# A change to a kernel

A Trainium2 kernel in Tile. Each change is traced through the code before it is run; then its result is given, and at the end why.

## The inputs

From the reference program:

~~~python
D_MODEL = 2048
BATCH = 1
SEQ = 256
DEPTH = 1
SGU_WIDTH = D_MODEL // 2
SGU_CHUNK = 128
SGU_GROUPS = 8
SGU_GROUP_DIM = SGU_WIDTH // SGU_GROUPS
HY_WIDTH = D_MODEL // 2
HY_ORDER = 2
HY_SHORT = 3
HY_EMB = 33
HY_BANDS = (HY_EMB - 1) // 2
HY_FILTER_HIDDEN = 64
HY_DIRS = 2
HY_DECAY_TARGET = 1e-2
HY_FAST_DECAY = 0.3
HY_SLOW_DECAY = 1.5
HY_FILTER_INIT_SCALE = 0.05
N_BRANCHES = 2
D_FF = 4 * D_MODEL
IN_WIDTH = 2 * SGU_WIDTH + (HY_ORDER + 1) * HY_WIDTH + N_BRANCHES * D_MODEL
N_MOD = 6
DEEPNORM_ALPHA = (2.0 * DEPTH) ** 0.25
DEEPNORM_BETA = (8.0 * DEPTH) ** -0.25
LN_EPS = 1e-5
DEPTH_2 = 2
N_MIXERS = 4
WIDTH = D_MODEL
EPS = 1e-6
CONV_WIDTH = 31
HG_HEAD_DIM = 128
HG_HEADS = WIDTH // HG_HEAD_DIM
HG_CHUNK = 64
DA_HEAD_DIM = 128
DA_HEADS = WIDTH // (2 * DA_HEAD_DIM)
DA_V_DIM = 2 * DA_HEAD_DIM
ROPE_THETA = 500000.0
ROPE_DIM = DA_HEAD_DIM // 4
Q_BLOCK = 128
FN_GROUPS = 8
FN_GROUP_DIM = WIDTH // FN_GROUPS
N_CONV = len(range(0, DEPTH_2, N_MIXERS))
def setup_inputs(seed=0):
    out = dict(first_inputs(seed))
    for name, value in second_inputs(seed + 1).items():
        if name != "x":
            out[name + "_2"] = value
    return out
def setup_inputs(seed=0):
    import zlib
    import numpy as np
    out = dict(_drawn_inputs(seed))
    spreads = {}
    factors = {'b_ada': 5.045,
     'b_in': 8.0,
     'sgu_ln_g': 8.0,
     'sgu_ln_b': 41.454,
     'sgu_b': 8.0,
     'hy_conv_b': 8.0,
     'hy_w1': 5.436,
     'hy_b1': 8.0,
     'hy_w2': 4.649,
     'hy_b2': 8.0,
     'hy_freq': 8.0,
     'hy_w3': 4.556,
     'b_o': 5.813,
     'b_m1': 8.0,
     'b_m2': 5.63,
     'conv_norm_2': 3.957,
     'conv_dw_b_2': 2.985,
     'conv_ln_g_2': 5.181,
     'conv_ln_b_2': 5.761,
     'hgrn_o_norm_2': 46.968,
     'hgrn_norm_2': 3.548,
     'hgrn_lb_fwd_2': 3.014,
     'hgrn_lb_bwd_2': 3.115}
    for name, (base, spread) in spreads.items():
        noise = np.random.default_rng([zlib.crc32(name.encode()), seed]).standard_normal(out[name].shape)
        drawn = base * np.exp(spread * noise) if base else spread * noise
        out[name] = __import__('jax').numpy.asarray(drawn.astype(out[name].dtype))
    for name, factor in factors.items():
        out[name] = (out[name] * factor).astype(out[name].dtype)
    return out
~~~

## The kernel

This version passes the check below. Parts that the changes do not touch are left out, as marked.

~~~python
import math
from collections import deque
import numpy as np
import concourse.bacc as bacc
import concourse.bass as bass
import concourse.tile as tile
from concourse import mybir
from concourse.bass_utils import run_bass_kernel_spmd
F32 = mybir.dt.float32
F32R = mybir.dt.float32r
I32 = mybir.dt.int32
U8 = mybir.dt.uint8
AF = mybir.ActivationFunctionType
OP = mybir.AluOpType
AX = mybir.AxisListType
PSUM = bass.MemoryType.PSUM
D = 2048
T = 256
KT = 16
ALPHA = float(2.0 ** 0.25)
TWO_PI = 2.0 * math.pi
C1 = 6.28125
C2 = float(np.float32(np.floor((TWO_PI - C1) * 2 ** 21) / 2 ** 21))
# ... lines 24 to 30 stand in the diff
    ("hgrn_norm", 16), ("lbf0", 16), ("lbf1", 16), ("lbb0", 16), ("lbb1", 16),
    ("o_norm", 1),
]
# ... lines 34 to 42 left out
ZH = [[16 + half * 4 + p * 8 + i for p in (2, 0, 1) for i in range(4)] for half in range(2)]
def spread(main, late, skip=0):
    out = main[:skip]
    main = main[skip:]
# ... lines 47 to 53 left out
def conv_order():
    out = []
    z = 0
    for j in range(16):
        out += [j, 16 + j]
        if ZFIRST <= j and z < 16 - ZTAIL:
            out.append(32 + z)
            z += 1
# ... lines 62 to 69 stand in the diff
        main.append(("w_br", j))
        if j + LEAD < 16:
            main += [("w_in", 40 + j + LEAD), ("w_in", 56 + j + LEAD)]
    main += [("w_o", j) for j in range(14)]
    plan += spread(main, ada[2] + ada[4] + ada[3], 2) + [("w_o", 14), ("w_o", 15)]
    main = []
    for c in range(4):
        main += [("w_m1", c * 16 + j) for j in range(16)]
        if c == 0:
            main = spread(main, ada[5], 2)
# ... lines 80 to 88 left out
class Kernel:
    def __init__(self, nc, tc, A, out):
        self.nc, self.tc, self.A, self.out = nc, tc, A, out
        self.side = deque()
        self.serial = deque()
        self.pre = []
    def col(self, name, j=0, n=1):
        o = OFF[name] + j
        return self.par[:, o:o + n]
    def start_stream(self):
        self.plan = make_plan()
        self.pos = 0
        self.mains = 0
        self.todo = deque(p for p in self.plan if p[0] != "w_ada")
        self.todo_ada = deque(p for p in self.plan if p[0] == "w_ada")
# ... lines 104 to 130 stand in the diff
        nc = self.nc
        src = w[:, half * 8:half * 8 + 8, :]
        t = self.hp.tile([128, 2, 8, 128], F32R, name="wh", tag="wh")
        nc.scalar.activation(t[:, 0], src, AF.Copy)
        nc.vector.tensor_tensor(t[:, 1], src, t[:, 0].bitcast(F32), op=OP.subtract)
        self.prepped.append((name, i, half, t))
# ... lines 137 to 141 left out
    def top_up(self, n):
        while self.mains < n and self.ready:
            self.prep()
    def take(self, name, i, half=0):
# ... lines 146 to 155 left out
    def add(self, gen):
        self.side.append(gen)
        return gen
# ... lines 159 to 174 left out
    def drain(self, gen):
        while gen in self.side:
# ... lines 177 to 183 left out
    def a8(self, pool=None):
        return (pool or self.ap).tile([128, 2048], F32, name="a8", tag="a8")
    def acts(self, n=2, pool=None):
        ts = [self.a8(pool).rearrange("p (k t) -> p k t", t=T) for _ in range(n)]
        return [ts[k // 8][:, k % 8, :] for k in range(8 * n)]
    def acts_r(self, n=2, pool=None):
        ts = [(pool or self.ap).tile([128, 8, T], F32R, name="a8", tag="a8", bufs=NA if pool is None else 2) for _ in range(n)]
        return [t[:, k, :] for t in ts for k in range(8)]
    def split_acts(self, n=2, pool=None):
        return list(zip(self.acts_r(n, pool), self.acts_r(n, pool)))
    def split(self, src, pair, eng=None, first=None):
# ... lines 195 to 200 left out
        (eng or nc.vector).tensor_tensor(lo, src, hi.bitcast(F32), op=OP.subtract)
    def mmt(self):
        return self.pm.tile([128, 512], F32, name="mm", tag="mm")
    def aux(self):
        return self.px.tile([128, 512], F32, name="aux", tag="aux")
    def tmp(self, n=256):
        return (self.tp if n == 256 else self.pa).tile([128, n], F32, name=f"t{n}", tag=f"t{n}", bufs=4)
    def mmk(self, out, w, k, act, start, stop):
        xh, xl = act
        mm = self.nc.tensor.matmul
# ... lines 211 to 213 left out
    def mm8(self, out, w, acts, start=True, stop=True):
        for k in range(8):
            self.mmk(out, w, k, acts[k], start and k == 0, stop and k == 7)
    def slots(self, keys, acts, evac, group=2, hold=0):
        keys = list(keys)
        g = min(group, len(keys))
        if g > 1:
            first = []
            while len(first) < g:
                self.adas()
                key = keys[len(first)]
                first.append((self.mmt(), [self.take(*key, h) for h in range(2)]))
            for k in range(16):
                for ps, w in first:
                    self.mmk(ps[:, :T], w[k // 8], k % 8, acts[k], k == 0, k == 15)
            self.top_up(NWH)
            held = [ps[:, :T] for ps, w in first]
            for i in range(g, g + hold):
                held.append(self.one(keys[i], acts))
            g += hold
            for i, ps in enumerate(held):
                evac(i, ps)
                if not hold:
                    self.tick()
        else:
# ... lines 239 to 247 stand in the diff
        self.adas()
        for half, out, acts in ((0, out0, acts0), (1, out1, acts1)):
            w = self.take(*key, half)
            for f in self.pre:
                f()
            self.pre = []
            self.top_up(NWH - 1)
# ... lines 255 to 291 stand in the diff
        nc = self.nc
        n = st["n"]
        st["n"] += 1
        sq = self.tmp()
        nc.scalar.activation(sq, y, AF.Square)
        new = ((y, sq) if st["mean"] else (sq,))
        if n == 0:
            st["first"] = new
        elif n < 15:
            if n == 1:
                st["acc"] = [self.tp.tile([128, 256], F32, name=f"sa{st['which']}{i}",
                                          tag=f"sa{st['which']}{i}", bufs=1) for i in range(len(new))]
            for i, a in enumerate(new):
                nc.gpsimd.tensor_tensor(st["acc"][i], st["acc"][i] if n > 1 else st["first"][i], a,
                                        op=OP.add)
# ... lines 307 to 314 left out
    def stats_sum(self, st, src, o):
# ... lines 316 to 319 left out
        for i, a in enumerate(src):
            for b in range(2):
                c = 4 * i + 2 * b + o
                self.nc.tensor.matmul(st["st"][:, c:c + 1], a[:, b * 128:b * 128 + 128],
                                      self.ones[:, 0:1], start=True, stop=True)
    def stat_fin(self, st, eps):
        nc = self.nc
# ... lines 327 to 335 stand in the diff
        if mean:
            nc.vector.tensor_tensor(v[:, 8:10], v[:, 4:6], v[:, 4:6], op=OP.mult)
            nc.vector.tensor_tensor(v[:, 10:12], v[:, 6:8], v[:, 8:10], op=OP.subtract)
            nc.vector.tensor_scalar(v[:, 12:14], v[:, 10:12], 0.0, eps, op0=OP.max, op1=OP.add)
        else:
            nc.vector.tensor_scalar(v[:, 12:14], v[:, 4:6], eps, None, op0=OP.add)
# ... lines 342 to 348 stand in the diff
        for i in range(n):
            nc.tensor.matmul(bc[:, i * 128:i * 128 + 128], self.ones, dg[:, i, :], start=True,
                             stop=True)
        return bc
    def run(self):
        nc, tc, A = self.nc, self.tc, self.A
        import contextlib
        with contextlib.ExitStack() as es:
            cp = es.enter_context(tc.tile_pool(name="consts", bufs=1))
            self.wp = es.enter_context(tc.tile_pool(name="wp", bufs=NW))
            self.hp = es.enter_context(tc.tile_pool(name="hp", bufs=NWH))
            self.dp = es.enter_context(tc.tile_pool(name="dp", bufs=1, space=bass.MemoryType.DRAM))
            self.ap = es.enter_context(tc.tile_pool(name="ap", bufs=NA))
            self.tp = es.enter_context(tc.tile_pool(name="tp", bufs=4))
            self.pa = self.tp
            self.pm = es.enter_context(tc.tile_pool(name="pm", bufs=4, space=PSUM))
            self.px = es.enter_context(tc.tile_pool(name="px", bufs=3, space=PSUM))
# ... lines 366 to 386 stand in the diff
                self.phase_a2()
# ... lines 388 to 434 stand in the diff
    def lower_bounds(self):
        nc = self.nc
        L = self.lb
        o = OFF["lbf0"]
        assert OFF["lbf1"] == o + 16 and OFF["lbb0"] == o + 32 and OFF["lbb1"] == o + 48
        tab = self.par[:, o:o + 64].rearrange("p (d r j) -> p d r j", d=2, r=2)
        t0, t1 = tab[:, :, 0, :], tab[:, :, 1, :]
        def v(i):
            return L[:, i, :].rearrange("p (d j) -> p d j", d=2)
        tt = nc.vector.tensor_tensor
        tt(v(0), t0, t1, op=OP.max)
        tt(v(1), t0, v(0), op=OP.subtract)
        tt(v(2), t1, v(0), op=OP.subtract)
        nc.scalar.activation(v(1), v(1), AF.Exp)
        nc.scalar.activation(v(2), v(2), AF.Exp)
        tt(v(3), v(1), v(2), op=OP.add)
        nc.vector.reciprocal(v(4), v(3))
        tt(v(1), v(1), v(4), op=OP.mult)
        tt(v(2), v(2), v(4), op=OP.mult)
        tt(v(3), v(1), v(2), op=OP.add)
        tt(v(6), v(3), v(1), op=OP.subtract)
        nc.vector.tensor_scalar(v(7), v(6), -1.0, 1.0, op0=OP.mult, op1=OP.add)
# ... lines 457 to 545 stand in the diff
        nc.sync.dma_start(wt, self.A["sgwt"].rearrange("p (g q) -> p g q", g=8))
        s = self.A["sgu_b"]
        nc.sync.dma_start(b2, bass.AP(tensor=s.tensor, offset=s.offset, ap=[[0, 128], [128, 8], [1, 128]]))
        self.sgwt, self.sgb2 = wt, b2
        yield
        yield
        for g4 in range(2):
            ps = self.aux()
            nc.tensor.matmul(ps, self.ones, wt[:, g4 * 4:g4 * 4 + 4, :].rearrange("p g q -> p (g q)"),
                             start=True, stop=True)
            for g in range(g4 * 4, g4 * 4 + 4):
                nc.vector.scalar_tensor_tensor(
                    b2[:, g, :], ps[:, (g % 4) * 128:(g % 4) * 128 + 128],
                    self.col("sgu_ln_b", g), b2[:, g, :], op0=OP.mult, op1=OP.add)
            yield
    def phase_a1(self):
        nc, tc = self.nc, self.tc
# ... lines 563 to 569 stand in the diff
            nc.gpsimd.memset(z[:, 0:1], 0.0)
# ... lines 571 to 584 stand in the diff
                return
            def g():
                yield
                pt = self.aux()
                for b in range(2):
                    nc.tensor.transpose(pt[:, b * 128:b * 128 + 128], dst[:, b * 128:b * 128 + 128],
                                        self.ident)
                i = j % 4
                nc.scalar.activation(vx[:, part, :, i * 128:(i + 1) * 128],
                                     pt[:, :T].rearrange("p (b c) -> p b c", b=2), AF.Copy)
            self.add(g())
# ... lines 596 to 604 stand in the diff
            K = load_k(0)
            yield
            yield
            for n in range(2):
                Y = []
                kk, kd0 = K
                for f in range(2):
                    ur, us = self.aux(), self.aux()
# ... lines 613 to 617 left out
                    kd = kd0 if f == 0 else kr
                    y = self.pa.tile([128, 2, 512], F32, name="yy", tag="yy", bufs=2)
# ... lines 620 to 629 left out
                if n == 0:
                    K = load_k(1)
                yield
                if n == 0:
                    for b in range(2):
                        ps = self.aux()
                        s = slice(b * 128, b * 128 + 128)
                        q = 0
                        for f in range(2):
                            for r in range(2):
                                nc.tensor.matmul(ps, self.dft[:, 4 + 2 * r + f, s], Y[f][:, r, :],
                                                 start=q == 0, stop=q == 3)
                                q += 1
                        tt(vt[:, b, :], ps, xt[:, b, :], op=OP.mult)
# ... lines 644 to 649 stand in the diff
                        q = 0
                        for f in range(2):
                            for r in range(2):
                                nc.tensor.matmul(ps[:, :T], Y[f][:, r, s], self.dft[:, 4 + 2 * r + f, :],
                                                 start=q == 0, stop=q == 3)
                                q += 1
                        j = half * 4 + i
                        t = self.tmp()
# ... lines 658 to 671 stand in the diff
            t = self.tmp()
            nc.scalar.activation(t, ps, AF.Gelu, bias=self.col("b_in", 8 + j))
            def g():
                yield
                pt = self.aux()
                for b in range(2):
                    nc.tensor.transpose(pt[:, b * 128:b * 128 + 128], t[:, b * 128:b * 128 + 128],
                                        self.ident)
# ... lines 680 to 696 left out
        self.drain(hy0)
        self.drain(hy1)
# ... lines 699 to 720 left out
        def gates(j):
            gts[j] = self.tmp(512).rearrange("p (a t) -> p a t", a=2)
            for a in range(2):
                ps = self.one(("w_in", 40 + a * 16 + j), h)
                nc.scalar.activation(gts[j][:, a, :], ps, AF.Sigmoid,
                                     bias=self.col("b_in", 40 + a * 16 + j))
# ... lines 727 to 730 left out
        for j in range(16):
            pb = self.mmt()
# ... lines 733 to 747 left out
    def phase_a2(self):
        nc = self.nc
        tt, stt, ts = nc.vector.tensor_tensor, nc.vector.scalar_tensor_tensor, nc.vector.tensor_scalar
        ma = self.ma
        x = self.load_x()
        b1 = self.der[:, 0, :]
# ... lines 754 to 776 left out
    def phase_ff(self):
        nc = self.nc
        tt, stt, ts = nc.vector.tensor_tensor, nc.vector.scalar_tensor_tensor, nc.vector.tensor_scalar
# ... lines 780 to 820 left out
    def phase_conv(self):
        nc = self.nc
        tt, stt, ts = nc.vector.tensor_tensor, nc.vector.scalar_tensor_tensor, nc.vector.tensor_scalar
# ... lines 824 to 848 left out
        zt = [t[:, k, :] for t in [self.pc.tile([128, 8, T], F32, name=f"zt{i}") for i in range(2)] for k in range(8)]
        st2 = self.stats_start(1)
        at = {}
# ... lines 852 to 854 left out
        def ev(i, ps):
            m = order[i]
            part, j = divmod(m, 16)
            rstd = rs()
            if part == 0:
                at[j] = self.pc.tile([128, 256], F32, name="at", tag="at", bufs=2)
# ... lines 861 to 876 left out
        def dw(j):
            v = vp[j % NVP]
            dwc = lambda k: dww[:, k * 16 + j:k * 16 + j + 1]
            acc = cv[j]
# ... lines 881 to 916 left out
        def fin():
            parts = [self.acts_r(1), self.acts_r(1, self.pc)]
            ca.extend(zip(parts[0] + parts[1], self.acts_r(1, self.pc) + self.acts_r(1)))
            yield
            bc = self.stat_fin(st2, 1e-6)
            for k in self.norm_apply(cv, bc):
                nc.scalar.activation(cv[k], cv[k], AF.Silu, bias=cb[:, k:k + 1], scale=cg[:, k:k + 1])
                product(k)
                if k % 2:
                    yield
# ... lines 927 to 938 left out
        self.slots([("conv_out", j) for j in range(16)], ca, evo)
# ... lines 940 to 942 left out
    def rms_late(self, st):
        nc = self.nc
        box = []
# ... lines 946 to 952 stand in the diff
        return get
    def phase_hgrn(self):
        nc = self.nc
        tt, stt, ts = nc.vector.tensor_tensor, nc.vector.scalar_tensor_tensor, nc.vector.tensor_scalar
        gt, gts = nc.gpsimd.tensor_tensor, nc.gpsimd.tensor_scalar
        act = nc.scalar.activation
        x, h, rs = self.x, self.h, self.rs
        mi = self.ap.tile([128, 7, 128], I32, name="a8", tag="a8")
# ... lines 961 to 967 stand in the diff
        def ev(i, ps):
            j, part = divmod(i, 4)
            rstd = rs()
            t = tl([128, 256], f"g{part}", 1 if part else 2)
            tt(t, ps, rstd, op=OP.mult)
# ... lines 973 to 975 left out
        def head(j, u):
            q, af, ab, iv = u
            L, M = self.lb[:, 6, :], self.lb[:, 7, :]
            K = tl([128, 2, 256], "K")
# ... lines 980 to 995 left out
            kd = self.tmp()
# ... lines 997 to 1000 left out
            def gather(m):
                a = K[:]
                src = bass.AP(tensor=a.tensor, offset=a.offset,
# ... lines 1004 to 1085 left out
        self.slots(keys, h, ev, hold=1)
# ... lines 1087 to 1093 left out
        self.slots([("hgrn_in", 64 + j) for j in range(16)], h, evz, group=1)
        self.flush()
        def evo(j, ps):
            t = self.tmp()
            tt(t, ps, x[j], op=OP.add)
            nc.sync.dma_start(self.out[j], t)
        self.slots([("hgrn_out", j) for j in range(16)], oa, evo)
# ... lines 1101 to 1108 stand in the diff
ZTAIL = 6
def slots_of(w):
    K, N = w.shape
    q = K // 2048
    return np.ascontiguousarray(w.reshape(q, 16, 128, N // 128, 128).transpose(3, 0, 2, 1, 4)
                                ).reshape(N // 128 * q, 128, 2048)
def shape_constants():
# ... lines 1116 to 1119 left out
    S = np.sin(ang)
# ... lines 1121 to 1132 left out
    dft = np.stack(rows, 1).astype(np.float32).reshape(128, 9 * 256)
# ... lines 1134 to 1137 left out
    arg = (bands * om).astype(np.float32).astype(np.float64)
    feats = np.concatenate([tl, np.cos(arg), -np.sin(arg)], axis=-1).astype(np.float32)
    lo, hi = math.log(1e-2) / 1.5, math.log(1e-2) / 0.3
    deltas = np.abs(np.linspace(lo, hi, 1024, dtype=np.float32))
    win = np.exp((-tl * deltas).astype(np.float32).astype(np.float64)).astype(np.float32)
    win = np.ascontiguousarray(win.reshape(2, 128, 1024).transpose(1, 0, 2)).reshape(128, 2048)
    i = np.arange(128)
    masks = []
    for lv in range(7):
        m = 1 << lv
        mk = ((i[:, None] // (2 * m)) == (i[None, :] // (2 * m))) & ((i[:, None] // m) != (i[None, :] // m))
        masks.append(mk)
    masks = np.stack(masks, 1).astype(np.int32).reshape(128, 7 * 128)
    return dft, feats, win, masks
def kernel(**I):
# ... lines 1153 to 1161 stand in the diff
    a["w_o"] = slots_of(I["w_o"][0])
    a["w_m1"] = slots_of(I["w_m1"][0])
    a["w_m2"] = slots_of(I["w_m2"][0])
    a["conv_in"] = slots_of(I["conv_w_in_2"][0])
    a["conv_out"] = slots_of(I["conv_w_out_2"][0])
# ... lines 1167 to 1173 stand in the diff
        "ln2_g": I["ln2_g"][0], "ln2_b": I["ln2_b"][0], "conv_norm": I["conv_norm_2"][0],
        "conv_dw_b": I["conv_dw_b_2"][0], "conv_ln_g": I["conv_ln_g_2"][0],
        "conv_ln_b": I["conv_ln_b_2"][0], "hgrn_norm": I["hgrn_norm_2"][0],
        "lbf0": I["hgrn_lb_fwd_2"][0], "lbf1": I["hgrn_lb_fwd_2"][1],
        "lbb0": I["hgrn_lb_bwd_2"][0], "lbb1": I["hgrn_lb_bwd_2"][1],
        "o_norm": I["hgrn_o_norm_2"][0],
    }
    a["conv_dw"] = np.ascontiguousarray(I["conv_dw_2"][0].reshape(496, 128).T)
    a["par"] = np.ascontiguousarray(
        np.concatenate([src[n].reshape(w, 128).T for n, w in VECS], axis=1))
# ... lines 1184 to 1198 stand in the diff
    a["xt"] = np.ascontiguousarray(I["x"][0].T.reshape(16, 128, 256).transpose(1, 0, 2)).reshape(128, 4096)
    nc = bacc.Bacc("TRN2", target_bir_lowering=False, num_devices=1)
    A = {}
    for k, v in a.items():
        A[k] = nc.dram_tensor(k, list(v.shape), mybir.dt.from_np(v.dtype), kind="ExternalInput").ap()
# ... lines 1204 to 1211 left out
~~~

## The check

Each version is built for the chip and then run in the instruction-level simulator with its race detector on. The run must end, and the outputs must be finite and agree with the reference within bounds. A version can fail by a data race, a semaphore race, a deadlock, NaN or inf, wrong values, a read of memory that it has not written, or a refusal by the build. The simulator fills memory that was never written with NaN and refuses most reads of bytes that still belong to an earlier tile. Tile gives a tile its slot at its first write; tiles of one tag take their slots in the order in which the code first writes them, while other ready work may be reordered; a deadlock over slots is found when the kernel is built. The race detector takes semaphore waits and drains, with what follows from them, as order. Queue order serves between TensorE's matmuls and transposes, except in the row-tile case below; on another engine it does not order a compute instruction's write after an earlier compute instruction's read, whatever the distance. It also counts as data races, when nothing orders them, two engines on one PSUM bank and 32-partition quadrant, reads included; two matmuls from different row tiles of one tiling mode into one bank and quadrant; and two Pool instructions in which different Q7 cores both read or both write the same 16 partitions, the cores being counted from each operand's start partition. A wait on an engine's compute instruction covers its earlier compute instructions. Most reads of SBUF or PSUM bytes last written under another tensor's name are refused, padding included.

## Change 1, to the kernel above

~~~diff
--- before.py
+++ after.py
@@ -24,7 +24,7 @@
 C3 = float(np.float32(TWO_PI - C1 - C2))
 MAGIC = 12582912.0
 VECS = [
-    ("c", 16), ("b_ada", 96), ("b_in", 72), ("sgu_ln_g", 8), ("sgu_ln_b", 8),
+    ("b_ada", 96), ("b_in", 72), ("sgu_ln_g", 8), ("sgu_ln_b", 8),
     ("hyw0", 24), ("hyw1", 24), ("hyw2", 24), ("hy_conv_b", 24), ("b_o", 16),
     ("ln1_g", 16), ("ln1_b", 16), ("b_m1", 64), ("b_m2", 16), ("ln2_g", 16), ("ln2_b", 16),
     ("conv_norm", 16), ("conv_dw_b", 16), ("conv_ln_g", 16), ("conv_ln_b", 16),
@@ -62,8 +62,8 @@
     return out + [32 + i for i in range(z, 16)]
 def make_plan():
     ada = [[("w_ada", v * 16 + k) for k in range(16)] for v in range(6)]
-    plan = ada[1] + ada[0]
-    main = [("w_in", m) for m in ZH[0] + ZH[1] + list(range(8, 16)) + list(range(0, 8))]
+    plan = []
+    main = [("w_in", m) for m in ZH[1] + list(range(8, 16)) + list(range(0, 8))]
     for j in range(LEAD):
         main += [("w_in", 40 + j), ("w_in", 56 + j)]
     for j in range(16):
@@ -104,27 +104,39 @@
         self.ready = deque()
         self.ready_ada = deque()
         self.prepped = deque()
-        self.start = 32
-        for _ in range(NADA):
-            self.fetch_ada(self.gp)
-        for _ in range(NW):
-            self.fetch_ada(self.wp)
+        self.first = deque()
+        for k in range(16):
+            self.first.extend([("w_ada", 16 + k), ("w_ada", k), ("w_s", k)])
+        self.arrived = deque()
+        for pool in (self.wp, self.gp):
+            for _ in range(NADA if pool is self.gp else NW):
+                self.fetch_first(pool)
     def load(self, pool, tag, name, i):
         t = pool.tile([128, KT, 128], F32, name=tag, tag=tag)
-        self.nc.sync.dma_start(t, self.A[name][i].rearrange("p (k m) -> p k m", m=128))
+        n = self.A[name].shape[-1] // 128
+        self.nc.sync.dma_start(t[:, :n], self.A[name][i].rearrange("p (k m) -> p k m", m=128))
         return t
     def fetch(self):
         if self.todo:
             name, i = self.todo.popleft()
             self.ready.append([name, i, self.load(self.wp, "w", name, i), 0])
-    def fetch_ada(self, pool):
-        if pool is self.wp and self.start == 0:
+    def fetch_ada(self):
+        if self.todo_ada:
+            name, i = self.todo_ada.popleft()
+            self.ready_ada.append(self.load(self.gp, "wa", name, i))
+    def fetch_first(self, pool):
+        if self.first:
+            name, i = self.first.popleft()
+            self.arrived.append((name, i, self.load(pool, "w" if pool is self.wp else "wa", name, i),
+                                 pool))
+        elif pool is self.wp:
             self.fetch()
-        elif self.todo_ada:
-            self.start = max(self.start - 1, 0)
-            name, i = self.todo_ada.popleft()
-            t = self.load(pool, "w" if pool is self.wp else "wa", name, i)
-            self.ready_ada.append((t, pool))
+        else:
+            self.fetch_ada()
+    def take_first(self, name, i):
+        a, b, t, pool = self.arrived.popleft()
+        assert (a, b) == (name, i)
+        return t, pool
     def prep(self):
         e = self.ready[0]
         name, i, w, half = e
@@ -239,9 +251,10 @@
             g = 0
         for i in range(g, len(keys)):
             evac(i, self.one(keys[i], acts))
-    def one(self, key, acts):
+    def one(self, key, acts, ps=None):
         self.adas()
-        ps = self.mmt()
+        if ps is None:
+            ps = self.mmt()
         self.pair(key, ps[:, :T], acts[:8], ps[:, :T], acts[8:], joined=True)
         return ps[:, :T]
     def pair(self, key, out0, acts0, out1, acts1, joined=False, start=True, stop=True):
@@ -255,37 +268,18 @@
             self.mm8(out, w, acts, start=start and (half == 0 or not joined),
                      stop=stop and (half == 1 or not joined))
             self.tick()
+    def dot(self, w, v, k):
+        w = w.rearrange("p k m -> p (k m)")
+        self.nc.vector.scalar_tensor_tensor(w, w, 1.0, self.cond, op0=OP.mult, op1=OP.mult,
+                                            accum_out=self.dots[:, v, k:k + 1])
     def ada(self):
         v, k = divmod(self.plan[self.pos][1], 16)
         self.pos += 1
-        w, pool = self.ready_ada.popleft()
-        w = w.rearrange("p k m -> p (k m)")
-        nc = self.nc
-        if k == 0:
-            self.acc = self.a8()
-            nc.vector.tensor_scalar(self.acc, w, self.cond[:, 0:1], None, op0=OP.mult)
-        else:
-            nc.vector.scalar_tensor_tensor(self.acc, w, self.cond[:, k:k + 1], self.acc,
-                                           op0=OP.mult, op1=OP.add)
-        self.fetch_ada(pool)
+        self.dot(self.ready_ada.popleft(), v, k)
+        self.fetch_ada()
         if k == 15:
-            acc = self.acc
-            def fin():
-                for j0 in (0, 8):
-                    ps = self.aux()
-                    for j in range(8):
-                        c = (j0 + j) * 128
-                        nc.tensor.matmul(ps[:, j:j + 1], acc[:, c:c + 128], self.ones[:, 0:1],
-                                         start=True, stop=True)
-                    m = self.mod[:, v, j0:j0 + 8]
-                    nc.vector.tensor_tensor(m, ps[:, :8], self.col("b_ada", v * 16 + j0, 8), op=OP.add)
-                    if v in (1, 4):
-                        nc.vector.tensor_scalar(m, m, 1.0, None, op0=OP.add)
-                    yield
-            if v == 0:
-                self.ada_fin = fin()
-            else:
-                self.add(fin()) if v > 1 else list(fin())
+            self.nc.vector.tensor_tensor(self.mod[:, v, :], self.dots[:, v, :], self.bada[:, v, :],
+                                         op=OP.add)
     def stats_start(self, which, mean=True):
         return {"n": 0, "mean": mean, "which": which, "st": self.st0[:, which * 8:which * 8 + 8]}
     def stats_add(self, st, y):
@@ -327,9 +321,9 @@
         self.stats_sum(st, st["acc"], 0)
         self.stats_sum(st, st["last"], 1)
         mean = st["mean"]
-        v = self.tp.tile([128, 16], F32, name="sv", tag="sv")
+        v = self.tp.tile([128, 16], F32, name="sv", tag="sv", bufs=2)
         n = 4 if mean else 2
-        r = self.tp.tile([128, 4], F32, name="sr", tag="sr")
+        r = self.tp.tile([128, 4], F32, name="sr", tag="sr", bufs=2)
         nc.vector.tensor_reduce(v[:, 0:n], st["st"][:, 0:2 * n].rearrange("p (a j) -> p a j", j=2),
                                 op=OP.add, axis=AX.X)
         nc.vector.tensor_scalar(v[:, 4:4 + n], v[:, 0:n], 1.0 / D, None, op0=OP.mult)
@@ -342,7 +336,8 @@
         nc.gpsimd.tensor_tensor(r[:, 0:2], v[:, 12:14], self.mhalf[:, 0:2], op=OP.pow)
         if mean:
             nc.vector.tensor_tensor(r[:, 2:4], v[:, 4:6], r[:, 0:2], op=OP.mult)
-        dg = self.tp.tile([128, 4, 128], F32, name="dg", tag="dg", bufs=1)
+        dg = self.tp.tile([128, 512], F32, name="dg", tag="dg", bufs=1)
+        dg = dg.rearrange("p (i c) -> p i c", i=4)
         for i in range(n):
             nc.vector.tensor_scalar(dg[:, i, :], self.ident, r[:, i:i + 1], None, op0=OP.mult)
         bc = self.aux()
@@ -366,21 +361,18 @@
             es.enter_context(tc.manual_schedule())
             self.st0 = self.px.tile([128, 512], F32, name="st", tag="st", bufs=1)
             self.par = cp.tile([128, NPAR], F32, name="par")
-            nc.scalar.dma_start(self.par, A["par"])
             self.ident = cp.tile([128, 128], F32, name="ident")
-            nc.scalar.dma_start(self.ident, A["ident"])
             self.ones = cp.tile([128, 128], F32, name="ones")
             nc.vector.memset(self.ones, 1.0)
             self.mhalf = cp.tile([128, 2], F32, name="mhalf")
             nc.vector.memset(self.mhalf, -0.5)
             self.mod = cp.tile([128, 6, 16], F32, name="mod")
             self.der = cp.tile([128, 12, 16], F32, name="der")
-            self.cond = cp.tile([128, 16], F32, name="cond")
-            nc.scalar.activation(self.cond, self.col("c", 0, 16), AF.Silu)
+            self.dots = cp.tile([128, 6, 16], F32, name="dots")
+            self.bada = self.col("b_ada", 0, 96).rearrange("p (v k) -> p v k", v=6)
             self.lb = cp.tile([128, 8, 32], F32, name="lb")
-            self.lower_bounds()
             with tc.tile_pool(name="gp", bufs=NADA) as self.gp:
-                self.start_stream()
+                self.cond = self.gp.tile([128, 2048], F32, name="cond", tag="cond", bufs=1)
                 with tc.tile_pool(name="pa", bufs=1) as self.pa:
                     self.phase_0()
                     self.phase_a1()
@@ -388,47 +380,81 @@
                 self.phase_ff()
             self.top_up(NWH)
             with tc.tile_pool(name="pc", bufs=1) as self.pc:
+                self.rp = self.pc
                 self.phase_conv()
             with tc.tile_pool(name="ph", bufs=2) as self.ph:
+                self.rp = self.ph
                 self.phase_hgrn()
             assert self.pos == len(self.plan)
     def phase_0(self):
-        nc = self.nc
+        nc, A = self.nc, self.A
+        s = A["c"]
+        nc.sync.dma_start(self.cond, bass.AP(tensor=s.tensor, offset=s.offset, ap=[[0, 128], [1, 2048]]))
+        nc.scalar.dma_start(self.par, A["par"])
+        self.start_stream()
         filt = self.filters()
         next(filt)
-        x = None
-        live = True
-        for n in range(32):
-            for _ in range(2 if n % 4 == 3 else 1):
-                if live:
-                    got = next(filt, "end")
-                    if got == "x":
-                        x = self.load_x()
-                    elif got == "end":
-                        live = False
-            self.ada()
+        nc.scalar.activation(self.cond, self.cond, AF.Silu)
+        x = self.acts()
+        self.load_half(x, 0)
+        zb = self.col("hy_conv_b", 0, 24)
+        zt = self.tmp()[:, 0:24]
+        nc.gpsimd.tensor_tensor(zt, self.col("b_in", 16, 24), self.col("hyw1", 0, 24), op=OP.mult)
+        nc.gpsimd.tensor_tensor(zb, zb, zt, op=OP.add)
+        for v in (1, 4):
+            nc.gpsimd.tensor_scalar(self.bada[:, v, :], self.bada[:, v, :], 1.0, None, op0=OP.add)
+        h = self.split_acts()
+        for _ in range(PRE):
+            next(filt)
+        acc = [self.mmt() for _ in range(4)] + [self.aux(), self.st0]
+        acc = [a[:, o:o + T] for a in acc for o in (0, T)]
+        def prepare(k):
+            for v in (1, 0):
+                w, pool = self.take_first("w_ada", v * 16 + k)
+                self.dot(w, v, k)
+                self.fetch_first(pool)
+            w, pool = self.take_first("w_s", k)
+            ws = [self.hp.tile([128, 2, 8, 128], F32R, name="wh", tag="wh") for _ in range(2)]
+            for i in range(2):
+                nc.scalar.activation(ws[i][:, 0, :6], w[:, i * 6:i * 6 + 6, :], AF.Copy)
+                (nc.gpsimd if i else nc.vector).tensor_tensor(
+                    ws[i][:, 1, :6], w[:, i * 6:i * 6 + 6, :], ws[i][:, 0, :6].bitcast(F32),
+                    op=OP.subtract)
+            nc.vector.tensor_tensor(self.mod[:, 0:2, k], self.dots[:, 0:2, k], self.bada[:, 0:2, k],
+                                    op=OP.add)
+            m1, m0 = self.mod[:, 1, k:k + 1], self.mod[:, 0, k:k + 1]
+            t = self.tmp()
+            nc.vector.tensor_scalar(t, x[k], m1, m0, op0=OP.mult, op1=OP.add)
+            nc.scalar.activation(h[k][0], x[k], AF.Identity, bias=m0, scale=m1)
+            nc.vector.tensor_tensor(h[k][1], t, h[k][0].bitcast(F32), op=OP.subtract)
+            self.fetch_first(pool)
+            return ws
+        mm = nc.tensor.matmul
+        ws = prepare(0)
+        for k in range(16):
+            nxt = prepare(k + 1) if k < 15 else None
+            if k == 3:
+                self.load_half(x, 8)
+                nc.scalar.dma_start(self.ident, A["ident"])
+            for i in range(12):
+                if i % 4 == 0:
+                    next(filt, None)
+                wt = ws[i // 6]
+                mm(acc[i], wt[:, 0, i % 6, :], h[k][0], start=k == 0 and i % 2 == 0, stop=False)
+                mm(acc[i], wt[:, 0, i % 6, :], h[k][1], start=False, stop=False)
+                mm(acc[i], wt[:, 1, i % 6, :], h[k][0], start=False, stop=k == 15 and i % 2 == 1)
+            ws = nxt
         for _ in filt:
             pass
-        h = self.split_acts()
-        self.top_up(2)
-        lag = deque()
-        for k in range(16):
-            if k in (0, 8):
-                next(self.ada_fin)
-            t = self.tmp()
-            m1, m0 = self.mod[:, 1, k:k + 1], self.mod[:, 0, k:k + 1]
-            nc.vector.tensor_scalar(t, x[k], m1, m0, op0=OP.mult, op1=OP.add)
-            nc.scalar.activation(h[k][0], x[k], AF.Identity, bias=m0, scale=m1)
-            lag.append((t, k))
-            while lag and (len(lag) > 2 or k == 15):
-                t, q = lag.popleft()
-                nc.vector.tensor_tensor(h[q][1], t, h[q][0].bitcast(F32), op=OP.subtract)
         self.h = h
+        self.z0 = acc
     def load_x(self):
         x = self.acts()
         for k in (0, 8):
-            self.nc.scalar.dma_start(self._pair(x, k), self.A["xt"][:, k * 256:k * 256 + 2048])
+            self.load_half(x, k)
         return x
+    def load_half(self, x, k):
+        self.nc.scalar.dma_start(self._pair(x, k), self.A["xt"][:, k * 256:k * 256 + 2048])
     def _pair(self, acts, k):
         a = acts[k]
         return bass.AP(tensor=a.tensor, offset=a.offset, ap=[a.ap[0], [1, 2048]])
@@ -457,89 +483,90 @@
     def filters(self):
         nc, A = self.nc, self.A
         tt = nc.vector.tensor_tensor
-        self.dft = self.pa.tile([128, 9, 256], F32, name="dft")
-        nc.scalar.dma_start(self.dft, A["dft"].rearrange("p (r c) -> p r c", r=9))
-        fe = self.a8()[:64, :1024]
-        nc.scalar.dma_start(fe[:, 0:387], A["hyp"])
-        w3 = [self.a8() for _ in range(2)]
-        nc.scalar.dma_start(w3[0][:64, :], A["hy_w3"][:, 0:2048])
-        nc.scalar.dma_start(w3[1][:64, :], A["hy_w3"][:, 2048:4096])
+        fe = self.pa.tile([128, 8, 128], F32, name="yy", tag="yy", bufs=2).rearrange("p a b -> p (a b)")
+        nc.scalar.dma_start(fe[:, 0:451], A["hyp"])
+        w3 = self.a8()
+        nc.scalar.dma_start(w3, A["hy_w3"])
         win = self.a8().rearrange("p (b c) -> p b c", b=2)
         nc.scalar.dma_start(win, A["win"].rearrange("p (b c) -> p b c", b=2))
-        skip = self.a8()[0:1, :]
-        nc.scalar.dma_start(skip, A["hy_skip"])
-        feats, w1, w2 = fe[:33, 0:256], fe[:33, 256:320], fe[:, 320:384]
-        b1, b2, fr = fe[:, 384:385], fe[:, 385:386], fe[:, 386:387]
+        skips = [self.tp.tile([128, 256], F32, name=f"sa{i}{j}", tag=f"sa{i}{j}", bufs=1)[0:1, :]
+                 for i in range(2) for j in range(2)]
+        for t in (self.tp.tile([128, 512], F32, name="dg", tag="dg", bufs=1), self.tmp(512)):
+            skips += [t[0:1, 0:T], t[0:1, T:512]]
+        for i, t in enumerate(skips):
+            nc.scalar.dma_start(t, A["hy_skip"][:, i * T:i * T + T])
+        self.dft = self.pa.tile([128, 9, 256], F32, name="dft")
         yield
-        hid = None
-        for lhs, rhs, b in ((w1, feats, b1), (w2, None, b2)):
+        hid = fe[:33, 0:256]
+        for lhs, P, o in ((fe[:33, 256:320], 64, 0), (fe[:64, 320:448], 128, 1)):
             ps = self.aux()
-            nc.tensor.matmul(ps[:64, :T], lhs, feats if rhs is not None else hid, start=True,
-                             stop=True)
-            a = self.tmp(512)[:64, :]
+            nc.tensor.matmul(ps[:P, :T], lhs, hid, start=True, stop=True)
+            a = self.tmp(512)[:P, :]
             arg, kk = a[:, 0:256], a[:, 256:512]
-            nc.vector.tensor_scalar(arg, ps[:64, :T], b, fr, op0=OP.add, op1=OP.mult)
-            yield
+            nc.vector.tensor_scalar(arg, ps[:P, :T], fe[:P, 448 + o:449 + o], fe[:P, 450:451],
+                                    op0=OP.add, op1=OP.mult)
             nc.vector.tensor_scalar(kk, arg, 1.0 / TWO_PI, None, op0=OP.mult)
             nc.vector.tensor_scalar(kk, kk, MAGIC, None, op0=OP.add)
             nc.vector.tensor_scalar(kk, kk, MAGIC, None, op0=OP.subtract)
+            yield
             for c in (C1, C2, C3):
                 nc.vector.scalar_tensor_tensor(arg, kk, -c, arg, op0=OP.mult, op1=OP.add)
             nc.vector.tensor_scalar(arg, arg, -3.1415925, 3.1415925, op0=OP.max, op1=OP.min)
-            hid = fe[:, 512:768] if rhs is not None else fe[:, 768:1024]
-            nc.scalar.activation(hid, arg, AF.Sin)
+            if o == 0:
+                hid = self.tmp()[:64, :]
+                nc.scalar.activation(hid, arg, AF.Sin)
+            else:
+                hid = fe[:, 451:963].rearrange("p (d c) -> p d c", d=2)
+                nc.gpsimd.memset(hid, 0.0)
+                for r in range(2):
+                    nc.scalar.activation(hid[r * 64:r * 64 + 64, r, :], arg[r * 64:r * 64 + 64, :],
+                                         AF.Sin)
+            if o == 0:
+                nc.scalar.dma_start(self.dft, A["dft"].rearrange("p (r c) -> p r c", r=9))
             yield
-        hs = [self.a8().rearrange("p (b c) -> p b c", b=2) for _ in range(2)]
-        hd = [self.a8().rearrange("p (b c) -> p b c", b=2) for _ in range(2)]
-        def gen(n, half, b):
-            c = slice(half * 512, half * 512 + 512)
-            lt = hid[:, b * 128:(b + 1) * 128]
-            pf, pb = self.aux(), self.mmt()
+        self.K = {}
+        self.kspec = self.dp.tile([2, 128, 2560], F32, name="kspec")
+        for half, n in ((1, 0), (1, 1), (0, 0), (0, 1)):
+            hsd = self.a8().rearrange("p (d b c) -> p d b c", d=2, b=2)
             o = n * 1024 + half * 512
-            nc.tensor.matmul(pf, lt, w3[0][:64, o:o + 512], start=True, stop=True)
-            nc.tensor.matmul(pb, lt, w3[1][:64, o:o + 512], start=True, stop=True)
-            yield
-            f1, f2 = self.tmp(512), self.tmp(512)
-            tt(f1, pf, win[:, b, c], op=OP.mult)
-            tt(f2, pb, win[:, b, c], op=OP.mult)
-            nc.gpsimd.tensor_tensor(hs[n][:, b, c], f1, f2, op=OP.add)
-            nc.gpsimd.tensor_tensor(hd[n][:, b, c], f1, f2, op=OP.subtract)
-        prev = None
-        for n in range(2):
-            for half in range(2):
+            for b in range(2):
+                s = slice(b * 128, b * 128 + 128)
+                for q in range(2):
+                    ps = self.aux()
+                    for d in range(2):
+                        nc.tensor.matmul(ps[:, d * T:d * T + T], hid[:, d, s],
+                                         w3[:, o + q * T:o + q * T + T], start=True, stop=True)
+                    f = self.tmp(512)
+                    c = half * 512 + q * T
+                    tt(f.rearrange("p (d c) -> p d c", d=2), ps.rearrange("p (d c) -> p d c", d=2),
+                       win[:, b, None, c:c + T].to_broadcast([128, 2, T]), op=OP.mult)
+                    for d in range(2):
+                        c = slice(q * T, q * T + T)
+                        nc.gpsimd.tensor_tensor(hsd[:, d, b, c], f[:, 0:T], f[:, T:512],
+                                                op=OP.subtract if d else OP.add)
+                        if b == 0 and d == 0:
+                            tt(hsd[0:1, 0, 0, c], hsd[0:1, 0, 0, c], skips[o // T + q], op=OP.add)
+                    yield
+            kk = self.a8().rearrange("p (r f c) -> p r f c", r=2, f=2)
+            kd = self.pa.tile([128, 512], F32, name="kd", tag="kd", bufs=2)
+            for which in range(5):
+                ps = self.aux()
                 for b in range(2):
-                    g = gen(n, half, b)
-                    next(g)
-                    if prev:
-                        list(prev)
-                    prev = g
+                    r, f = divmod(which, 2)
+                    lt = (self.dft[:, 8, b * 128:b * 128 + 128] if which == 4 else
+                          self.dft[:, 2 * r + b, f * 128:f * 128 + 128])
+                    nc.tensor.matmul(ps, lt, hsd[:, which in (2, 3), b], start=b == 0, stop=b == 1)
+                nc.scalar.activation(kd if which == 4 else kk[:, r, f, :], ps, AF.Copy)
+                if which < 4:
                     yield
-        list(prev)
-        yield
-        for n in range(2):
-            tt(hs[n][0:1, 0, :], hs[n][0:1, 0, :], skip[:, n * 1024:(n + 1) * 1024], op=OP.add)
-        yield "x"
-        self.kspec = self.dp.tile([4, 128, 2560], F32, name="kspec")
-        for n in range(2):
-            for half in range(2):
-                c = slice(half * 512, half * 512 + 512)
-                kk = self.a8().rearrange("p (r f c) -> p r f c", r=2, f=2)
-                kd = self.tmp(512)
-                for which in range(5):
-                    ps = self.aux()
-                    src = hs[n] if which in (0, 1, 4) else hd[n]
-                    for b in range(2):
-                        r, f = divmod(which, 2)
-                        lt = (self.dft[:, 8, b * 128:b * 128 + 128] if which == 4 else
-                              self.dft[:, 2 * r + b, f * 128:f * 128 + 128])
-                        nc.tensor.matmul(ps, lt, src[:, b, c], start=b == 0, stop=b == 1)
-                    dst = kd if which == 4 else kk[:, r, f, :]
-                    nc.scalar.activation(dst, ps, AF.Copy)
-                    yield
-                nc.vector.memset(kk[0:1, 1, 0, :], 0.0)
-                d = self.kspec[half * 2 + n]
+            nc.gpsimd.memset(kk[0:1, 1, 0, :], 0.0)
+            if half:
+                d = self.kspec[n]
                 nc.scalar.dma_start(d[:, 0:2048].rearrange("p (r f c) -> p r f c", r=2, f=2), kk)
                 nc.scalar.dma_start(d[:, 2048:2560], kd)
+            else:
+                self.K[n] = kk, kd
+            yield
     def sgu_bias(self):
         nc = self.nc
         wt, b2 = [self.pa.tile([128, 8, 128], F32, name="yy", tag="yy", bufs=2) for _ in range(2)]
@@ -563,7 +590,7 @@
         tt, stt, ts = nc.vector.tensor_tensor, nc.vector.scalar_tensor_tensor, nc.vector.tensor_scalar
         h = self.h
         x2 = self.a8().rearrange("p (g t) -> p g t", t=T)
-        yb = self.split_acts(1)
+        yb = []
         zb = []
         for i in range(2):
             z = self.pa.tile([128, 258], F32, name=f"zb{i}")
@@ -571,14 +598,16 @@
             nc.gpsimd.memset(z[:, 257:258], 0.0)
             zb.append(z)
         cnt = [0]
-        def ev_h(m, vx, ps):
+        def ev_h(m, vx, ps, zz=None):
             part, j = divmod(m, 8)
-            z = zb[cnt[0] % 2]
-            cnt[0] += 1
+            z = zz
+            if z is None:
+                z = zb[cnt[0] % 2]
+                cnt[0] += 1
             nc.scalar.activation(z[:, 1:257], ps, AF.Identity, bias=self.col("b_in", 16 + m))
             dst = x2[:, j, :] if part == 2 else self.tmp()
-            ts(dst, z[:, 1:257], self.col("hyw1", m), self.col("hy_conv_b", m), op0=OP.mult,
-               op1=OP.add)
+            nc.scalar.activation(dst, ps, AF.Identity, bias=self.col("hy_conv_b", m),
+                                 scale=self.col("hyw1", m))
             stt(dst, z[:, 0:256], self.col("hyw0", m), dst, op0=OP.mult, op1=OP.add)
             stt(dst, z[:, 2:258], self.col("hyw2", m), dst, op0=OP.mult, op1=OP.add)
             if part == 2:
@@ -596,9 +625,11 @@
         def hyena(half, vx):
             vt, xt = vx[:, 0], vx[:, 1]
             def load_k(n):
+                if half == 0:
+                    return self.K.pop(n)
                 kk = self.a8().rearrange("p (r f c) -> p r f c", r=2, f=2)
-                kd = self.pa.tile([128, 512], F32, name="kd", tag="kd", bufs=1)
-                d = self.kspec[half * 2 + n]
+                kd = self.pa.tile([128, 512], F32, name="kd", tag="kd", bufs=2)
+                d = self.kspec[n]
                 nc.sync.dma_start(kk, d[:, 0:2048].rearrange("p (r f c) -> p r f c", r=2, f=2))
                 nc.sync.dma_start(kd, d[:, 2048:2560])
                 return kk, kd
@@ -644,6 +675,8 @@
                         yield
                     yield
                 else:
+                    if half == 0:
+                        yb.extend(self.split_acts(1))
                     for i in range(4):
                         ps = self.aux()
                         s = slice(i * 128, i * 128 + 128)
@@ -658,14 +691,30 @@
                         tt(t, ps[:, :T], x2[:, j, :], op=OP.mult)
                         self.split(t, yb[j], nc.gpsimd)
                         yield
-        def z_hyena(half):
-            vx = self.a8().rearrange("p (a b c) -> p a b c", a=2, b=2)
-            ms = ZH[half]
-            self.slots([("w_in", m) for m in ms], h, lambda i, ps: ev_h(ms[i] - 16, vx, ps),
-                       group=1 if half else 2)
-            return self.add(hyena(half, vx))
-        hy0 = z_hyena(0)
-        hy1 = z_hyena(1)
+        def vx_tile():
+            return self.a8().rearrange("p (a b c) -> p a b c", a=2, b=2)
+        vx = vx_tile()
+        zz = self.a8()[:, :7 * 258].rearrange("p (i t) -> p i t", t=258)
+        nc.gpsimd.memset(zz[:, :, 0:1], 0.0)
+        nc.gpsimd.memset(zz[:, :, 257:258], 0.0)
+        def ev0():
+            for i, ps in enumerate(self.z0):
+                ev_h(ZH[0][i] - 16, vx, ps, zz[:, i, :] if i < 7 else None)
+                if i % 2:
+                    yield
+        e0 = self.add(ev0())
+        hy0 = None
+        vx1 = None
+        self.top_up(NWH - 1)
+        self.lower_bounds()
+        for i, m in enumerate(ZH[1]):
+            ps = self.one(("w_in", m), h, self.aux() if i < 2 else None)
+            if hy0 is None and e0 not in self.side:
+                hy0 = self.add(hyena(0, vx))
+            if vx1 is None:
+                vx1 = vx_tile()
+            ev_h(m - 16, vx1, ps)
+        hy1 = self.add(hyena(1, vx1))
         vn = self.a8().rearrange("p (b c) -> p b c", b=2)
         bst = self.pa.tile([128, 2, 8, 6], F32, name="bst")
         def ev_v(j, ps):
@@ -946,7 +995,7 @@
         def get():
             if not box:
                 bc = self.stat_fin(st, 1e-6)
-                r = self.tp.tile([128, 256], F32, name="rstd", tag="rstd", bufs=1)
+                r = self.rp.tile([128, 256], F32, name="rstd", tag="rstd", bufs=1)
                 nc.scalar.activation(r, bc[:, :T], AF.Copy)
                 box.append(r)
             return box[0]
@@ -961,7 +1010,8 @@
         nc.scalar.dma_start(mi, self.A["masks"].rearrange("p (l c) -> p l c", l=7))
         msk = self.ph.tile([128, 7, 128], U8, name="msk", tag="msk", bufs=1)
         nc.vector.tensor_copy(msk, mi)
-        o = self.acts()
+        o = [t[:, k, :] for t in [self.ph.tile([128, 8, T], F32, name=f"o{i}", tag=f"o{i}", bufs=1)
+                                  for i in range(2)] for k in range(8)]
         cur = {}
         def tl(shape, tag, bufs=2):
             return self.ph.tile(shape, F32, name=tag, tag=tag, bufs=bufs)
@@ -1101,8 +1151,9 @@
 NW = 3
 NWH = 4
 NADA = 2
-NA = 11
+NA = 10
 NPOOL = 14
+PRE = 5
 NVP = 5
 NSTEP = 6
 ZFIRST = 0
@@ -1153,9 +1204,10 @@
     I = {k: np.asarray(v) for k, v in I.items()}
     f = np.float32
     a = {}
-    a["w_ada"] = np.ascontiguousarray(I["w_ada"][0].reshape(16, 128, 6, 2048).transpose(2, 0, 1, 3)
-                                      ).reshape(96, 128, 2048)
+    a["w_ada"] = np.ascontiguousarray(I["w_ada"][0].T).reshape(96, 128, 2048)
     a["w_in"] = slots_of(I["w_in"][0])
+    a["w_s"] = np.ascontiguousarray(I["w_in"][0].reshape(16, 128, 72, 128)[:, :, ZH[0]]
+                                    ).reshape(16, 128, 1536)
     wa = I["w_branch_a"][0].reshape(8, 128, 16, 128)
     wb = I["w_branch_b"][0].reshape(8, 128, 16, 128)
     a["w_br"] = np.ascontiguousarray(np.concatenate([wa, wb], 0).transpose(2, 1, 0, 3)).reshape(16, 128, 2048)
@@ -1167,7 +1219,7 @@
     a["hgrn_in"] = slots_of(I["hgrn_w_in_2"][0])
     a["hgrn_out"] = slots_of(I["hgrn_w_out_2"][0])
     src = {
-        "c": I["c"][0], "b_ada": I["b_ada"][0], "b_in": I["b_in"][0], "sgu_ln_g": I["sgu_ln_g"][0],
+        "b_ada": I["b_ada"][0], "b_in": I["b_in"][0], "sgu_ln_g": I["sgu_ln_g"][0],
         "sgu_ln_b": I["sgu_ln_b"][0], "hyw0": I["hy_conv_w"][0, 0], "hyw1": I["hy_conv_w"][0, 1],
         "hyw2": I["hy_conv_w"][0, 2], "hy_conv_b": I["hy_conv_b"][0], "b_o": I["b_o"][0],
         "ln1_g": I["ln1_g"][0], "ln1_b": I["ln1_b"][0], "b_m1": I["b_m1"][0], "b_m2": I["b_m2"][0],
@@ -1184,15 +1236,17 @@
     a["ident"] = np.eye(128, dtype=f)
     dft, feats, win, masks = shape_constants()
     a["dft"], a["win"], a["masks"] = dft, win, masks
-    hyp = np.zeros((64, 387), f)
+    hyp = np.zeros((128, 451), f)
     hyp[:33, 0:256] = feats.T
     hyp[:33, 256:320] = I["hy_w1"][0]
-    hyp[:, 320:384] = I["hy_w2"][0]
-    hyp[:, 384] = I["hy_b1"][0]
-    hyp[:, 385] = I["hy_b2"][0]
-    hyp[:, 386] = I["hy_freq"][0]
+    for o in (0, 64):
+        hyp[:64, 320 + o:384 + o] = I["hy_w2"][0]
+        hyp[o:o + 64, 448] = I["hy_b1"][0]
+        hyp[o:o + 64, 449] = I["hy_b2"][0]
+        hyp[o:o + 64, 450] = I["hy_freq"][0]
     a["hyp"] = hyp
-    a["hy_w3"] = np.ascontiguousarray(I["hy_w3"][0])
+    a["hy_w3"] = np.concatenate([I["hy_w3"][0][:, :2048], I["hy_w3"][0][:, 2048:]], axis=0)
+    a["c"] = I["c"]
     a["hy_skip"] = np.ascontiguousarray(I["hy_skip"][0].reshape(1, 2048))
     a["sgwt"] = np.ascontiguousarray(I["sgu_w"][0].transpose(2, 0, 1)).reshape(128, 1024)
     a["sgu_b"] = np.ascontiguousarray(I["sgu_b"][0].reshape(1, 1024))
~~~

### Trace

1. Hunks in order.
- `VECS` drops `c`; `make_plan` drops `ada[1]`, `ada[0]`, `ZH[0]`.
- The stream gains `first` (48 loads: `w_ada 16+k`, `w_ada k`, `w_s k`) over tags `w` (3 slots) and `wa` (2); `load` writes `t[:, :n]`.
- `one` accepts a `ps`. `dot` replaces the `acc` chain with `accum_out` into `dots`.
- `sv`, `sr` go to 2 buffers; `dg` becomes [128,512].
- `run`: `cond` [128,2048] in `gp`; the `par` and `ident` loads and `lower_bounds` move; `rp` is new.
- `phase_0`: 12 accumulators in 4 `mm` banks, 1 `aux` bank and `st0`; `prepare`; `ident` at k=3.
- `filters`: `fe` in `yy`, stacked `w3`, `skips` in `sa*`, `dg`, `t512`; `hsd`; `self.K`; `kspec` of 2.
- `phase_a1`: `yb` late, `zz`, `ev0`, `kd` with 2 buffers, `vx1`.
- `rstd` to `rp`; `o` to `ph`; `NA` 10, `PRE` 5; host layouts.

2. Stream. The first 5 loads are ada16, ada0, s0 in `wp` and ada17, ada1 in `gp`. `prepare(0)` takes three and refills s1, ada18, ada2, each after the code that reads the taken tile. `arrived` stays in `first` order, so the assert holds up to s15. After 43 refills `first` is empty, and the last five give 3 `fetch` and 2 `fetch_ada`. For `w_s`, n=1536/128=12, and the reads are `w[:, 0:6]` and `w[:, 6:12]`, which lie inside the written part.

3. `dot`. `w_ada.T` reshaped to (96,128,2048) puts output column v·2048+k·128+p on partition p, with the contraction on the free axis. `cond` is c broadcast by `[[0,128],[1,2048]]` and then passed through Silu. The sum matches `bada[:, v, k]`. The +1 for v=1,4 moves into `bada` on gpsimd, after the `par` load. Both SBUF inputs start at partition 0. `dots[:,0:2,k]` is written by the two dots just above its read.

4. Is `x` loaded before it is read? `load_half(x,0)` covers `x[0..7]`. `x[8]` is first read in `prepare(8)` at k=7, and `load_half(x, 8)` is at k=3. `ident` is also loaded at k=3, and its first printed reader is the transpose in `g()` in `phase_a1`.

5. Two groups per bank. `acc[2b]` and `acc[2b+1]` share a bank in columns 0:256 and 256:512. `start=k == 0 and i % 2 == 0` sets the flag once per bank. The odd group's first matmul finds clear bits and overwrites. The Trainium skill, "PSUM — Partial Sum Buffer", gives this idiom for disjoint columns. All these matmuls have M=128 and K=128. `stop` on the odd group only has no effect on the data.

6. PSUM slots. 4+3+1=8 banks. `acc` holds one `aux`, which leaves two for `filters`, and each `ps` there is read before the third is written. In `phase_a1`, i=0,1 use `aux`. ZH[0] = 32..35, 16..19, 24..27. `ev0` advances two accumulators per tick, with two ticks per `one`. Could `aux` deadlock while `acc[8:9]` is held?
- `one` 0 takes slot A; its ticks run i=0..3 (part 2, no transposes); `ev_h` then frees A.
- `one` 1 takes B; each slot that a `g()` transpose takes is freed by its own copy.
- i=2 takes `mm` bank 0, already read at i=0,1.

The `tick` body is left out, so the rate of advance is not confirmed. `st0` (i=10,11) is read before any printed stats matmul.

7. Matmul row tiles in `filters`. Layer 1 has K=33, M=64 and layer 2 has K=64, M=128. Both start at partition 0 in separate tiles. The new filter matmuls use `hid[:, d, s]` over 128 rows: d=0 is nonzero on rows 0–63 against the forward `w3`, and d=1 on rows 64–127 against the backward `w3`. The two writes into one bank are full-array. The second `start=True` clears bits only, and nothing accumulates. `hid` = `fe[:,451:963]` is memset before the Sin writes, and `fe[:,0:451]` is fully loaded.

8. `skips`. For (half,n)=(1,0), o=512 and the index is 2+q. For (1,1) it is 6,7; for (0,0) 0,1; for (0,1) 4,5. Each is the column `o+q*T` of `hy_skip`. Indices 6,7 hold one of the 4 `t512` slots until (1,1), and `a` and `f` rotate in the other three. The `sa*` shapes equal those in `stats_add`, and the slots are released before stats start.

9. Pool cores. The gpsimd ops on `hsd`, `zb`, `bada` and `ws[1]` start at partition 0 on every operand. `memset(kk[0:1,1,0,:])` touches partition 0, after the ACT write that Tile tracks.

10. Filter yields. The count is 1+4+4×(4+4+1)=41. The first `next`, `PRE`=5 and 3 per k consume them, so `filters` ends near k=12. `dft` is loaded at yield 3 and first read after yield 9.

11. `a8` slots, NA=10. Before the loop, `w3`, `win` and x0 are written (3).
- `PRE` reaches the first filter step, so `hsd` makes 4.
- `prepare(0)` writes h hi0 and lo0, making 6.
- `kk(1,0)` makes 7; then `hsd` is freed and `kk` is freed after its DMA.
- x1 at k=3: w3, win, x0, x1, hi0, lo0 plus hsd and kk is 8.
- The stretches are (1,0) calls 5–13, (1,1) 14–22, (0,0) 23–31, (0,1) 32–40, and k covers calls 6+3k..8+3k.
- At k=7, `prepare(8)` writes hi1, lo1. x0's last read was in `prepare(7)`. Live: w3, win, x1, 4 h, hsd (8), and `kk(0,0)` at call 27 makes 9.
- Call 32 (k=8): the old hsd is free and the new one keeps the count at 9. The last reads of w3 and win are at call 35, and `kk(0,1)` at call 36 gives x1, 4 h, hsd, 2 kk = 8.

12. `a8` in `phase_a1`. 4 h, 2 K, x2, vx, zz, vx1 is exactly 10, with x1 freed after `prepare(15)`. `zz` is freed when `ev0` passes i=6, and `K(0)` after hyena(0) n=0. `yb` (2 tiles) has both of those to use. `load_k(0)` of half 1, `vn` and the gelu tiles then depend on the interleave in lines left out. With 2 `kd` buffers, the half-1 load needs K[0]'s `kd` released after n=0 of hyena(0), which starts near i=3, while `hy1` is added after i=11.

13. `ev_h` values. `dst = ps·w1 + zb'` with `zb' = conv_b + b_in·w1` equals `(ps+b_in)·w1 + conv_b`. Both PSUM reads are on ACT. `zz` has 7×258=1806 ≤ 2048, with edges memset. `w_s` block i is `ZH[0][i]`, matching `acc[i]`. Could `hy0` remain None? `e0` needs 7 advances against 24 ticks.

14. SBUF. The change adds `cond` at 8 KiB and removes one `a8` at 8 KiB. `kd` gains 2 KiB, `rstd` leaves `tp` (−1 KiB), and `sv`/`sr` shrink slightly. In hgrn, `ph` gains 16+1 KiB while `ap` loses 8, with `gp` and `pa` closed. The `ph` total cannot be formed from the printed lines.

15. Weighing. No printed line gives a certain fault. The riskiest new access is the shared-bank accumulation, whose data `start=k == 0 and i % 2 == 0` keeps right. The possible faults, in order, are a slot deadlock on `a8` at exactly 10 in step 12, a build refusal for space in `ph`, and an ordering gap around `accum_out`. The forecast is a pass, with moderate confidence.

Verdict before the run: it passes the check (chance of passing: 60 in 100).

### Result

The version passed the check.

## Why change 1 passed

A near version failed with a data race:

~~~text
PsumBankConflict: PSUM bank conflict (core 0): PE WRITE(aux_171) and the earlier PE WRITE(aux_171) both use PSUM bank 6, partitions 0-31, and nothing orders them: the earlier instruction is PE instruction #3 and engine PE is only synchronized with PE instructions through #2. PSUM collision: two Tensor Engine matmuls from different row tiles (stationary operands at SBUF partitions 0 and 64, tiling mode 64x128) write the same PSUM bank quadrant (partitions 0-127 and 0-127) without ordering. The PE array runs different row tiles of one tiling mode concurrently; on trn2 this is NRT error 1004 (PSUM_COLLISION) at 4 or more fp32 columns per matmul and silently wrong sums at 1-2 columns.
[cut]
~~~

From that version to this one (the hunks that bear on the fault; 3 others are left out):

~~~diff
--- before.py
+++ after.py
@@ -513,6 +513,13 @@
                 nc.vector.scalar_tensor_tensor(arg, kk, -c, arg, op0=OP.mult, op1=OP.add)
             nc.vector.tensor_scalar(arg, arg, -3.1415925, 3.1415925, op0=OP.max, op1=OP.min)
-            hid = fe[:P, 451 + o * 256:707 + o * 256]
-            nc.scalar.activation(hid, arg, AF.Sin)
+            if o == 0:
+                hid = self.tmp()[:64, :]
+                nc.scalar.activation(hid, arg, AF.Sin)
+            else:
+                hid = fe[:, 451:963].rearrange("p (d c) -> p d c", d=2)
+                nc.gpsimd.memset(hid, 0.0)
+                for r in range(2):
+                    nc.scalar.activation(hid[r * 64:r * 64 + 64, r, :], arg[r * 64:r * 64 + 64, :],
+                                         AF.Sin)
             if o == 0:
                 nc.scalar.dma_start(self.dft, A["dft"].rearrange("p (r c) -> p r c", r=9))
@@ -528,7 +535,6 @@
                     ps = self.aux()
                     for d in range(2):
-                        r = slice(d * 64, d * 64 + 64)
-                        nc.tensor.matmul(ps[:, d * T:d * T + T], hid[r, s],
-                                         w3[r, o + q * T:o + q * T + T], start=True, stop=True)
+                        nc.tensor.matmul(ps[:, d * T:d * T + T], hid[:, d, s],
+                                         w3[:, o + q * T:o + q * T + T], start=True, stop=True)
                     f = self.tmp(512)
                     c = half * 512 + q * T
~~~

The place most likely to break is the pair of filter matmuls in `filters`. They write `ps[:, d * T:d * T + T]` for d=0 and d=1 into one `aux` bank, 2 × 256 fp32 columns.

The near version used `hid[r, s]` and `w3[r, ...]` with `r = slice(d * 64, d * 64 + 64)`. Its stationary operands therefore started at partitions 0 and 64, which are the two row tiles of mode 64x128 that the message names. Both wrote all 128 partitions of bank 6, with queue order alone between them.

The rule comes from the message. The Trainium skill, "PSUM — Partial Sum Buffer", agrees: different row tiles may not use one bank at the same time, and disjoint columns do not help.

This version passes `hid[:, d, s]` and `w3[:, ...]`. Both start at partition 0 with K=128, so there is one row tile and TensorE program order is enough.

The values stay right through `nc.gpsimd.memset(hid, 0.0)` followed by `hid[r * 64:r * 64 + 64, r, :]`. Block d is nonzero only on rows 64d to 64d+63, so it selects one half of the stacked `hy_w3`. The memset also gives the other 64 rows a writer before the matmul reads them. A chip run of either version: not run.

The trace in hindsight. Step 7 decided it: both writes into the bank are full-array, and `hid` is zeroed first.

Step 10 holds on the 41 yields and on `dft`: with the opening yield as yield 1, the load stands just before yield 3, the four filter steps end at yields 6 to 9, and the first `dft` matmul follows yield 9. It is off by one at "ends near k=12": the first `next` and `PRE` take 6 yields and each k takes 3, so yield 41 falls in k=11. 

The pass settles the open doubts on `a8` slots, `aux` slots, `ph` space and `accum_out` ordering, the last in the simulator only. Steps 6, 12, 13 and 14 rested on left-out lines: the `tick` body, the interleave and the `ph` tiles.

To carry over. When a change stacks two K=64 operands on partitions 0 and 64 and their matmuls write one PSUM tile, compare the start partitions of the stationary operands: different row tiles of one tiling mode must not share a bank and quadrant unordered, even in disjoint columns. If K=128 with zero padding is used instead, check that the padded rows are written before the matmul reads them.
